# A change to a kernel

A Trainium2 kernel in raw Bass. Each change is traced through the code before it is run; then its result is given, and at the end why.

## The inputs

From the reference program:

~~~python
D_MODEL = 1024
BATCH = 1
SEQ = 1024
DEPTH = 2
MIX_WIDTH = D_MODEL
A_WIDTH = MIX_WIDTH // 2
B_WIDTH = MIX_WIDTH - A_WIDTH
A_HEADS = 8
A_HEAD_DIM = A_WIDTH // A_HEADS
B_HEADS = 8
CHUNK = 128
CONV_WIDTH = 3
IN_COLS = 2 * A_WIDTH + 3 * B_WIDTH
POOL_WINDOWS = (2, 4, 8, 16)
POOL_GROUPS = len(POOL_WINDOWS)
POOL_GROUP_DIM = D_MODEL // POOL_GROUPS
N_GROUPS = 4
EXPERTS_PER_GROUP = 8
N_EXPERTS = N_GROUPS * EXPERTS_PER_GROUP
TOP_K = 2
D_EXPERT = D_MODEL // 2
DISPATCH_BLOCK = 128
EPS = 1e-6
N_EVEN = (DEPTH + 1) // 2
N_ODD = DEPTH // 2
kernel_name = "hybrid_sgu_conv_pool_hmoe_adaln"
_drawn_inputs = setup_inputs
def setup_inputs(seed: int = 0) -> dict:
    key = jax.random.key(seed)
    ks = jax.random.split(key, 24)
    D = D_MODEL
    def nrm(k, shape, scale):
        return jax.random.normal(k, shape, jnp.float32) * scale
    gate_offset = jnp.concatenate([jnp.zeros((2 * D,), jnp.float32), jnp.ones((D,), jnp.float32),
                                   jnp.zeros((2 * D,), jnp.float32), jnp.ones((D,), jnp.float32)])
    return {
        "x": nrm(ks[0], (BATCH, SEQ, D), 1.0),
        "c": nrm(ks[1], (BATCH, D), 1.0),
        "w_ada": nrm(ks[2], (DEPTH, D, 6 * D), 0.25 * D ** -0.5),
        "b_ada": nrm(ks[3], (DEPTH, 6 * D), 0.02) + gate_offset,
        "norm_mix_g": 1.0 + nrm(ks[4], (DEPTH, D), 0.02),
        "norm_ffn_g": 1.0 + nrm(ks[5], (DEPTH, D), 0.02),
        "w_in_even": nrm(ks[6], (N_EVEN, D, IN_COLS), D ** -0.5),
        "sgu_norm_g": 1.0 + nrm(ks[7], (N_EVEN, A_WIDTH), 0.02),
        "w_spatial": nrm(ks[8], (N_EVEN, A_HEADS, CHUNK, CHUNK), CHUNK ** -0.5),
        "b_spatial": 1.0 + nrm(ks[9], (N_EVEN, A_HEADS, CHUNK), 0.02),
        "conv_w": nrm(ks[10], (N_EVEN, CONV_WIDTH, B_WIDTH), CONV_WIDTH ** -0.5),
        "w_out_even": nrm(ks[11], (N_EVEN, MIX_WIDTH, D), MIX_WIDTH ** -0.5),
        "w_pool": nrm(ks[12], (N_ODD, POOL_GROUPS, POOL_GROUP_DIM, POOL_GROUP_DIM), POOL_GROUP_DIM ** -0.5),
        "pool_scale": 1.0 + nrm(ks[13], (N_ODD, D), 0.02),
        "w_group_router": nrm(ks[14], (DEPTH, D, N_GROUPS), D ** -0.5),
        "b_group_router": nrm(ks[15], (DEPTH, N_GROUPS), 0.01),
        "w_expert_router": nrm(ks[16], (DEPTH, D, N_EXPERTS), D ** -0.5),
        "b_expert_router": nrm(ks[17], (DEPTH, N_EXPERTS), 0.01),
        "moe_w_gate": nrm(ks[18], (DEPTH, N_EXPERTS, D, D_EXPERT), D ** -0.5),
        "moe_w_up": nrm(ks[19], (DEPTH, N_EXPERTS, D, D_EXPERT), D ** -0.5),
        "moe_w_down": nrm(ks[20], (DEPTH, N_EXPERTS, D_EXPERT, D), D_EXPERT ** -0.5),
        "final_norm_g": 1.0 + nrm(ks[21], (D,), 0.02),
    }
def setup_inputs(seed=0):
    import zlib
    import numpy as np
    out = dict(_drawn_inputs(seed))
    spreads = {}
    factors = {'sgu_norm_g': 8.575,
     'pool_scale': 10.155,
     'b_group_router': 26.301,
     'b_expert_router': 11.318,
     'final_norm_g': 7.581,
     'norm_ffn_g': 3.132,
     'b_spatial': 4.304}
    for name, (base, spread) in spreads.items():
        noise = np.random.default_rng([zlib.crc32(name.encode()), seed]).standard_normal(out[name].shape)
        drawn = base * np.exp(spread * noise) if base else spread * noise
        out[name] = __import__('jax').numpy.asarray(drawn.astype(out[name].dtype))
    for name, factor in factors.items():
        out[name] = (out[name] * factor).astype(out[name].dtype)
    return out
~~~

## The kernel

This version passes the check below. Parts that the changes do not touch are left out, as marked.

~~~python
import concourse.bass as bass
from concourse import mybir
from contextlib import ExitStack
class Chain:
    def __init__(self, engine, sem):
        self.engine, self.sem, self.count, self.index = engine, sem, 0, None
    def value(self):
        return self.count if self.index is None else self.index * self.per + self.count
    def link(self, ins):
        self.count += 1
        ins.then_inc(self.sem, 1)
        self.engine.wait_ge(self.sem, self.value())
# ... lines 13 to 17 left out
def hybrid_trunk(nc, x, c, w_ada, b_ada, norm_mix_g, norm_ffn_g, w_in_even, sgu_norm_g, w_spatial,
# ... lines 19 to 23 left out
    P = 128
    S, D = x.shape[1], x.shape[2]
    NT, KD = S // P, D // P
    LAYERS = w_ada.shape[0]
    A = D // 2
    KA = A // P
    HEADS = w_spatial.shape[1]
    HD = A // HEADS
    NG, NE = w_group_router.shape[2], w_expert_router.shape[2]
    EG = NE // NG
    FE = moe_w_gate.shape[3]
    KF = FE // P
# ... lines 36 to 46 left out
    CH = 512
    HALF = D // 2
    assert NT == KD == 8 and LAYERS == 2 and P == w_spatial.shape[2] and CH == FE == A
    NMOD = 6
    SH_M, SC_M, G_M, SH_F, SC_F, G_F = range(NMOD)
# ... lines 52 to 66 left out
    with ctx:
        KB = 1024
# ... lines 69 to 71 left out
        Z0 = W0 + 96 * KB
# ... lines 73 to 78 left out
        def at(name, shape, off, dt=F32):
            return nc.alloc_sbuf_tensor_at(name, shape, dt, offset=off)
# ... lines 81 to 88 left out
        xr = at("x_rows", [P, NT, D], X0)
        SLOT = 16 * KB
        SA, SB_, SC, SD, SE, SF = [W0 + i * SLOT for i in range(6)]
# ... lines 92 to 94 left out
        high = [at(f"unit_high{k}", [P, UNIT], SE + 8 * KB * k, F32R) for k in range(len(KINDS))]
        gate_x = at("extra_gate_w", [P, KD, FE], SE)
# ... lines 97 to 103 stand in the diff
        cond = [at(f"cond_w{q}", [P, D], X0 + (16 + 4 * q) * KB) for q in range(CONDS)]
        gain_in = at("gain_row_in", [1, D], T0 + 8 * KB)
        row_kept = at("mod_row", [1, D], T0 + 4 * KB)
        PARTS = [(0, m) for m in range(2, NMOD)] + [(1, m) for m in range(NMOD)]
# ... lines 108 to 110 left out
        GAINED = [n for n, q in enumerate(PARTS) if q in GAIN_OF]
        STORED = [n for n, q in enumerate(PARTS) if q not in ((0, G_M), (0, G_F))]
        PART_BEHIND = {4 + 9 * n // 4: n for n in range(len(PARTS))}
        hT = at("h_columns", [P, KD, S], H0)
        h_lo = at("h_columns_low", [P, KD, S], H0, F32R)
        h_hi = at("h_columns_high", [P, KD, S], SA, F32R)
        RING, HRING = 4, 2
        HI0 = SF + 8 * KB
        piece = [at(f"in_w{q}", [P, KD, P], SC + 4 * q * KB) for q in range(RING)]
        piece_lo = [at(f"in_w_low{q}", [P, KD, P], SC + 4 * q * KB, F32R) for q in range(RING)]
        piece_hi = [at(f"in_w_high{q}", [P, KD, P], HI0 + 4 * q * KB, F32R) for q in range(HRING)]
        PIECES = 4 * KA
# ... lines 123 to 128 left out
        out_parts = [at("out_w0", [P, 4, D], SC), at("out_w4", [P, 2, D], HI0),
                     at("out_w6", [P, 1, D], SD + 4 * KB), at("out_w7", [P, 1, D], T0)]
        out_w = [part[:, q, :] for part, n in zip(out_parts, (4, 2, 1, 1)) for q in range(n)]
        low_parts = [at(f"out_w_low{i}", [P, n, D], o, F32R)
                     for i, (n, o) in enumerate(((4, SC), (2, HI0), (1, SD + 4 * KB), (1, T0)))]
        out_lo = [part[:, q, :] for part, n in zip(low_parts, (4, 2, 1, 1)) for q in range(n)]
# ... lines 135 to 139 left out
        wsT = at("spatial_wT", [P, HEADS, P], Z0)
        bsp = at("spatial_bias", [P, KA, P], SD)
        gv = at("sgu_gain", [P, A], SD + 2 * KB)
        conv_t = at("conv_out", [P, S], T0)
        v_sq = at("v_squares", [P, A], T0 + 4 * KB)
# ... lines 145 to 150 stand in the diff
        b_ffn = [at("ffn_shift_row0", [P, D], H0 + 28 * KB), at("ffn_shift_row1", [P, D], H0 + 12 * KB)]
        tmp_row = [at("modulate_tmp0", [P, D], T0 + 8 * KB), at("modulate_tmp1", [P, D], H0 + 16 * KB)]
        YB = 4
        y_in = [at(f"y_in{s}", [P, 2, D], SE + 8 * s * KB) for s in range(YB)]
# ... lines 155 to 160 left out
        xn = [at(f"xn{s}", [P, D], Z0 + 4 * KB * s) for s in range(2)]
        hTt = [at(f"h_tile_columns{s}", [P, KD, P], Z0 + (8 + 4 * s) * KB) for s in range(2)]
# ... lines 163 to 198 left out
        before = routing("tiles_before", [P, NT + 1, NE])
# ... lines 200 to 218 left out
        ident = small("ident", [P, P])
        ones = small("ones", [P, P])
        lower = small("strictly_before", [P, P])
        vec_rows = at("vector_rows", [P, P], T0)
        vec = small("vector_columns", [P, 64])
        c_e = small("c_exp", [P, KD])
        c_act = small("c_act", [P, KD])
        mod_c = small("mod_columns", [P, 2, KD])
        a_m = small("a_mix", [P, KD])
# ... lines 228 to 235 left out
        X_IN, N_FFN0, N_MIX1, N_FFN1, N_FINAL = range(5)
        ss = small("sum_squares", [P, 5, NT])
        sd = small("root_mean_square", [P, 5, NT])
        rstd = small("rstd", [P, 5, NT])
# ... lines 240 to 251 left out
        eid_f = routing("extra_expert_f", [1, XB + 2])
        extra = [small(f"extra_experts{l}", [1, XB + 2], I32) for l in range(LAYERS)]
# ... lines 254 to 260 stand in the diff
        BANK = [ps[:, i * CH:(i + 1) * CH] for i in range(8)]
# ... lines 262 to 268 stand in the diff
        vec_loaded, const_loaded = sem("vec_loaded"), sem("const_loaded")
        x_loaded = [sem(f"x_loaded{i}") for i in range(4)]
        bias_loaded = [sem(f"bias_loaded{q}") for q in range(2)]
        cond0_loaded = [sem(f"cond0_loaded{q}") for q in range(4)]
        cond_loaded = [sem(f"cond_loaded{q}") for q in range(CONDS)]
        gain_loaded = sem("gain_loaded")
        piece_loaded = [sem(f"piece_loaded{q}") for q in range(RING)]
# ... lines 276 to 283 left out
        consts = sem("consts")
        bands_ready = sem("bands_ready")
# ... lines 286 to 298 stand in the diff
        ws_T, ws_kept, ws_masked = sem("ws_T"), sem("ws_kept"), sem("ws_masked")
        v_done, v_sq_done, v_rs_half, v_ready = sem("v_done"), sem("v_sq_done"), sem("v_rs_half"), sem("v_ready")
# ... lines 301 to 322 left out
        mixed1_done, x_mixed1 = sem("mixed1_done"), sem("x_mixed1")
        out_ready, out_stored = sem("out_ready"), sem("out_stored")
# ... lines 325 to 332 stand in the diff
            return PIECES + 3 + q
        def mix_high(t):
            return PIECES + 2 + (KD + t if t else 0)
        def mix_low(t):
            return PIECES + 2 + (len(LOW_BY_POOL) + t if t else 0)
        def mix_tile(part, t):
            return (yaT if part == 0 else ybT)[:, :, t * P:(t + 1) * P]
        def load_piece(queue, w):
            at_col = col["cbux"[w // KA]] * A + w % KA * P
            queue.dma_start(piece[w % RING][:, :, :], inv[:, :, at_col:at_col + P])\
                 .then_inc(piece_loaded[w % RING], 16)
        @block.sync
# ... lines 345 to 362 stand in the diff
            def part_loads(n):
                l, m = PARTS[n]
                if n >= 2:
                    sp.wait_ge(cond_used, KD * (n - 1))
                sp.dma_start(bias[n % 2][0:1, :], b_ada[l:l + 1, m * D:(m + 1) * D]).then_inc(bias_loaded[n % 2], 16)
                for k in range(KD):
                    if KD * n + k >= CONDS:
                        sp.wait_ge(cond_used, KD * n + k - CONDS + 1)
                    sp.dma_start(cond[k % CONDS][:, :],
                                 w_ada[l].rearrange("(k p) n -> k p n", p=P)[k, :, m * D:(m + 1) * D])\
                      .then_inc(cond_loaded[k % CONDS], 16)
            for l in range(LAYERS):
                sp.dma_start(r_w[l][:, :, 0:NG],
                             w_group_router[l].rearrange("(p k) n -> p k n", p=P)).then_inc(const_loaded, 16)
                sp.dma_start(r_w[l][:, :, NG:NR],
# ... lines 378 to 384 stand in the diff
            sp.dma_start(v_w[:, :, :], inv[:, :, col["v"] * A:(col["v"] + 1) * A]).then_inc(v_loaded, 16)
# ... lines 386 to 390 left out
            sp.wait_ge(proj_done, 8 * KA)
            sp.wait_ge(conv_done, 1)
            ow = w_out_even[0].rearrange("(k p) n -> p k n", p=P)
            for part, q0, n in zip(out_parts, (0, 4, 6, 7), (4, 2, 1, 1)):
                sp.dma_start(part[:, :, :], ow[:, q0:q0 + n, :]).then_inc(out_w_loaded, 16)
# ... lines 396 to 399 left out
            for i in range(4):
                sp.dma_start(xr[:, 2 * i:2 * i + 2, :], xv[:, 2 * i:2 * i + 2, :]).then_inc(x_loaded[i], 16)
            def load_unit(i):
# ... lines 403 to 406 left out
                if kind[0] == "D":
                    src = moe_w_down[l, e].rearrange("(p h k) d -> h p (k d)", p=P, h=2)
                else:
                    src = (moe_w_gate if kind[0] == "G" else moe_w_up)[l, e].rearrange("(p h k) f -> h p (k f)", p=P, h=2)
                sp.dma_start(raw[i % SLOTS][:, :], src[h]).then_inc(unit_loaded[i % SLOTS], 16)
# ... lines 412 to 448 left out
            for dst, src in ((a1b, SC_M), (b1b, SH_M)):
                sp.dma_start(dst[:, :], mod_dram[1][src].partition_broadcast(P)).then_inc(rows1_loaded, 16)
            for dst, src in ((a_ffn[1], SC_F), (b_ffn[1], SH_F)):
                sp.dma_start(dst[:, :], mod_dram[1][src].partition_broadcast(P)).then_inc(ffn1_loaded, 16)
# ... lines 453 to 472 left out
        def _(pool):
# ... lines 474 to 476 left out
            def note(ins, chain=pool_chain):
                made[0] += 1
# ... lines 479 to 485 stand in the diff
            note(g.memset(eps[:, :], EPS))
# ... lines 487 to 495 left out
            note(g.affine_select(out=ident[:, :], in_=ident[:, :], compare_op=ALU.not_equal, fill=1.0,
                                 base=0, pattern=[[-1, P]], channel_multiplier=1))
            note(g.affine_select(out=lower[:, :], in_=lower[:, :], compare_op=ALU.is_ge, fill=0.0,
# ... lines 499 to 505 stand in the diff
            g.sem_inc(acc_init, 1)
            def piece_low(w):
# ... lines 508 to 518 stand in the diff
            pool.wait_ge(ws_kept, 1)
            g.affine_select(out=wsT[:, :, :], in_=wsT[:, :, :], compare_op=ALU.is_ge, fill=0.0, base=0,
# ... lines 521 to 525 left out
            def tile_low(t):
                pool.wait_ge(w_high, mix_high(t))
                for part in range(2):
                    half = slice(part * KA, (part + 1) * KA)
                    last = g.tensor_tensor(y_lo[t % 2][:, half, :], mix_tile(part, t),
                                           y_hi[t % 2][:, half, :].bitcast(F32), ALU.subtract)
                last.then_inc(w_low, 1)
            tile_low(0)
            for q in LOW_BY_POOL:
                pool.wait_ge(w_high, out_high(q))
                g.tensor_tensor(out_lo[q], out_w[q], out_hi[:, q, :].bitcast(F32), ALU.subtract).then_inc(w_low, 1)
# ... lines 537 to 539 left out
            def bands():
# ... lines 541 to 567 left out
                g.sem_inc(bands_ready, 1)
            def gather_rows(l, index, dst, done):
                g.sem_inc(transfers, 1)
# ... lines 571 to 573 left out
            def scatter_rows(l, index, src, done):
                g.sem_inc(transfers, 1)
                g.indirect_dma_start(out=y_dram[l],
                                     out_offset=bass.IndirectOffsetOnAxis(ap=index, axis=0),
                                     in_=src[:, :], in_offset=None,
                                     bounds_check=last_assignment, oob_is_err=False).then_inc(done, 16)
# ... lines 580 to 588 left out
            for l in range(LAYERS):
# ... lines 590 to 613 left out
                with pool.If(count > 0):
                    g.sem_inc(m["free"], 1)
                    with pool.Fori(0, XB) as j:
                        with pool.If(j < count):
# ... lines 618 to 622 left out
                            g.sem_inc(m["free"], 1)
                g.sem_inc(moe_done, 1)
        @block.scalar
        def _(act):
            a = nc.scalar
            ch = Chain(act, act_chain)
            def root(which, t0, t1):
                return a.activation(sd[:, which, t0:t1], ss[:, which, t0:t1], ACT.Sqrt, bias=eps[:, :], scale=1.0 / D)
# ... lines 631 to 658 stand in the diff
            def part_row(n):
                l, m = PARTS[n]
# ... lines 661 to 665 left out
                else:
                    act.wait_ge(part_summed, n + 1)
                    if l == 0 and m in (G_M, G_F):
                        a.activation(grow[0 if m == G_M else 1][:, :], ROWS[n % 2], ACT.Copy).then_inc(row_out, 1)
                        return
                    act.wait_ge(row_stored, 16 * STORED.index(n)) if STORED.index(n) else None
                    a.activation(row_kept[0:1, :], ROWS[n % 2][0:1, :], ACT.Copy).then_inc(row_out, 1)
                    act.wait_ge(row_out, n + 1)
# ... lines 674 to 692 stand in the diff
                if u == 8 * KA - 4:
                    act.wait_ge(v_loaded, 16)
                    a.activation(v_hi[:, :, :], v_w[:, :, :], ACT.Copy).then_inc(w_high, 1)
            act.wait_ge(ws_T, 1)
            act.wait_ge(conv_done, 1)
            a.activation(wsT[:, :, :], PT.rearrange("p (k q) -> p k q", q=P), ACT.Copy).then_inc(ws_kept, 1)
            act.wait_ge(row_stored, 16 * len(STORED))
            def entry_squares(l, t):
# ... lines 701 to 710 left out
                root(which, t, t + 1).then_inc(n_ss, 1)
            def columns(dst, src):
                return a.activation(dst[:, :, :], src.rearrange("p (k q) -> p k q", q=P), ACT.Copy)
            def entry_columns(l, t):
# ... lines 715 to 718 left out
                columns(hTt[t % 2], PT).then_inc(n_T_kept, 1)
            for k in range(NT):
# ... lines 721 to 723 left out
                a.activation(v_sq[:, :], BANK[k % 2], ACT.Square).then_inc(v_sq_done, 1)
# ... lines 725 to 727 left out
                a.activation(vsd[:, :], vss[:, :], ACT.Sqrt, bias=eps[:, :], scale=1.0 / HD).then_inc(v_rs_half, 1)
# ... lines 729 to 737 left out
            for q in range(KD):
                a.activation(out_hi[:, q, :], out_w[q], ACT.Copy).then_inc(w_high, 1)
# ... lines 740 to 768 left out
            def moe(l):
# ... lines 770 to 797 left out
                with act.If(count > 0):
                    with act.Fori(0, XB) as j:
                        with act.If(j < count):
                            act.wait_ge(m["pe"], 4 * j + 1)
                            columns(xT_x, PT).then_inc(m["act"], 1)
                            act.wait_ge(m["pe"], 4 * j + 2)
                            a.activation(sig[:, :], BANK[0], ACT.Silu).then_inc(m["act"], 1)
# ... lines 805 to 808 left out
            for k in range(NT + 4):
                if k < NT:
                    act.wait_ge(combined, k + 1)
                    ch.link(a.activation(y_in[k % YB][:, 1, :], xr[:, k, :], ACT.Square,
                                         accum_out=ss[:, N_MIX1, k:k + 1]))
                    root(N_MIX1, k, k + 1).then_inc(c_ss, 1)
# ... lines 815 to 829 left out
            for k in range(NT + 2):
                if k < NT:
                    act.wait_ge(combined, NT + k + 1)
                    ch.link(a.activation(y_in[k % YB][:, 1, :], xr[:, k, :], ACT.Square,
                                         accum_out=ss[:, N_FINAL, k:k + 1]))
                    root(N_FINAL, k, k + 1).then_inc(c_ss, 1)
                if k >= 2:
                    act.wait_ge(out_ready, k - 1)
                    act.dma_start(outv[:, k - 2, :], xr[:, k - 2, :]).then_inc(out_stored, 16)
        @block.vector
        def _(dve):
            v = nc.vector
            ch = Chain(dve, dve_chain)
# ... lines 843 to 880 stand in the diff
                if STORED.index(n):
                    dve.wait_ge(row_stored, 16 * STORED.index(n))
                v.scalar_tensor_tensor(out=row_kept[0:1, :], in0=ROWS[n % 2][0:1, :], scalar=GAIN_OF[PARTS[n]][1],
                                       in1=gain_in[0:1, :], op0=ALU.add, op1=ALU.mult).then_inc(row_out, 1)
            def part_sum(n):
# ... lines 886 to 890 left out
                for k in range(KD):
                    dve.wait_ge(cond_loaded[k % CONDS], n * 32 + 16 * (k // CONDS + 1))
                    ch.link(v.scalar_tensor_tensor(out=acc[n % 2][:, :], in0=cond[k % CONDS][:, :],
                                                   scalar=c_act[:, k:k + 1],
                                                   in1=acc[n % 2][:, :] if k else bias[n % 2][:, :],
                                                   op0=ALU.mult, op1=ALU.add))
                    v.sem_inc(cond_used, 1)
                v.sem_inc(acc_ready, 1)
# ... lines 899 to 911 left out
            dve.wait_ge(proj_kept, 6 * KA)
            dve.wait_ge(row_stored, 16 * len(STORED))
            for m in range(KA):
                for half in range(2):
                    u = 6 * KA + 2 * m + half
                    dve.wait_ge(proj_done, u + 1)
                    part = zT[:, m, half * CH:(half + 1) * CH]
                    v.tensor_tensor(part, BANK[u % 4], part, ALU.mult).then_inc(z_kept, 1)
                dve.wait_ge(z_kept, 2 * m + 2)
                conv(m)
            v.sem_inc(conv_done, 1)
            def v_norm(t):
                dve.wait_ge(v_sq_done, t + 1)
                v.tensor_reduce(out=vss[:, :], in_=v_sq[:, :].rearrange("p (h d) -> p h d", d=HD),
                                axis=AX.X, op=ALU.add).then_inc(v_ms_ready, 1)
# ... lines 927 to 930 left out
                dst = v_n[t % 2][:, :].rearrange("p (h d) -> p h d", d=HD)
# ... lines 932 to 1106 left out
            def moe(l):
# ... lines 1108 to 1147 left out
                with dve.If(count > 0):
                    xch = Chain(dve, m["chain"])
                    with dve.Fori(0, XB) as j:
                        with dve.If(j < count):
# ... lines 1152 to 1156 left out
                            v.sem_inc(m["dve"], 1)
# ... lines 1158 to 1160 left out
                            v.scalar_tensor_tensor(out=y_o[1][:, :], in0=PA[1], scalar=gate_c[:, :],
                                                   in1=grow[1][:, :], op0=ALU.mult, op1=ALU.mult).then_inc(m["dve"], 1)
            def combine(l, t):
                dve.wait_ge(y_in_loaded[t % YB], 16 * ((l * NT + t) // YB + 1))
                ch.link(v.tensor_tensor(xr[:, t, :], xr[:, t, :], y_in[t % YB][:, 0, :], ALU.add))
                v.tensor_tensor(xr[:, t, :], xr[:, t, :], y_in[t % YB][:, 1, :], ALU.add).then_inc(combined, 1)
            moe(0)
            dve.wait_ge(rows1_loaded, 16 * 3)
            for k in range(NT + 3):
                if k < NT:
                    combine(0, k)
                if 0 <= k - 1 < NT:
# ... lines 1173 to 1180 left out
                    v.tensor_tensor(h_r[t % 2][:, :], h_r[t % 2][:, :], b1b[:, :], ALU.add).then_inc(h_ready, 1)
                if 0 <= k - 3:
                    entry_rows(1, k - 3)
                if 0 <= k - 2 < NT:
# ... lines 1185 to 1188 left out
                    v.tensor_tensor(xr[:, t, :], xr[:, t, :], tmp, ALU.add).then_inc(x_mixed1, 1)
            moe(1)
            dve.wait_ge(final_loaded, 16)
            for k in range(NT + 1):
                if k < NT:
                    combine(1, k)
                if k >= 1:
                    t = k - 1
                    dve.wait_ge(c_ss, NT + t + 1)
                    ch.link(v.reciprocal(rstd[:, N_FINAL, t:t + 1], sd[:, N_FINAL, t:t + 1]))
                    v.scalar_tensor_tensor(out=xr[:, t, :], in0=xr[:, t, :], scalar=rstd[:, N_FINAL, t:t + 1],
                                           in1=grow[0][:, :], op0=ALU.mult, op1=ALU.mult).then_inc(out_ready, 1)
        @block.tensor
        def _(pe):
            mm = nc.tensor.matmul
            def rows_to_columns(dst, src):
                for k in range(KD):
# ... lines 1206 to 1228 stand in the diff
                    pe.wait_ge(row_out, n - 1)
                if n < 2:
                    pe.wait_ge(mod_ready0, 1)
                for half in range(2):
# ... lines 1233 to 1263 stand in the diff
                last = nc.tensor.transpose(PT[:, h * P:(h + 1) * P], ws_raw[:, h, :], ident[:, :])
            last.then_inc(ws_T, 1)
            def entry_T(l, t):
# ... lines 1267 to 1270 left out
                rows_to_columns(PT, xn[t % 2]).then_inc(n_T, 1)
            def entry_logits(l, t):
                pe.wait_ge(n_T_kept, l * NT + t + 1)
                for k in range(KD):
                    last = mm(PL[:, t * NR:(t + 1) * NR], hTt[t % 2][:, k, :], r_w[l][:, k, :],
                              start=k == 0, stop=k == KD - 1)
                last.then_inc(logit_done, 1)
            pe.wait_ge(w_low, PIECES + 1)
            pe.wait_ge(z_kept, 2 * KA)
# ... lines 1280 to 1302 left out
            for k in range(NT + 3):
                if k < NT:
                    pe.wait_ge(w_low, mix_low(k))
                    if k >= 2:
                        pe.wait_ge(x_mixed, k - 1)
                    for half in range(2):
                        dst, cols = PA[1 - k % 2][:, half * CH:(half + 1) * CH], slice(half * CH, (half + 1) * CH)
                        for q in range(KD):
                            if k == 0 and half == 0:
                                if q in LOW_BY_POOL:
                                    pe.wait_ge(w_low, mix_low(0) + LOW_BY_POOL.index(q) + 1)
# ... lines 1314 to 1332 left out
            def gate_unit(n, kind):
                i, k = AT[n, kind], KINDS.index(kind)
                dst, h = BANK[0 if kind[0] == "G" else 1], int(kind[1])
                pe.wait_ge(unit_low, i + 1)
                for j in range(KD // 2):
                    q, cols = h * (KD // 2) + j, slice(j * FE, (j + 1) * FE)
# ... lines 1339 to 1342 left out
            def down_unit(n, kind):
                i, k, h = AT[n, kind], KINDS.index(kind), int(kind[1])
                pe.wait_ge(unit_low, i + 1)
                for half in range(2):
                    for j in range(KF // 2):
                        q, cols = h * (KF // 2) + j, slice(j * D + half * CH, j * D + (half + 1) * CH)
# ... lines 1349 to 1429 left out
            for k in range(NT + 5):
                if 0 <= k - 1 < NT:
# ... lines 1432 to 1435 left out
                    for q in range(KD):
                        g = q // 2
                        part = PA[0][:, q * P:(q + 1) * P]
# ... lines 1439 to 1477 left out
~~~

## The check

Each version is built for the chip and then run in the instruction-level simulator with its race detector on. The run must end, and the outputs must be finite and agree with the reference within bounds. A version can fail by a data race, a semaphore race, a deadlock, NaN or inf, wrong values, a read of memory that it has not written, or a refusal by the build. The simulator fills memory that was never written with NaN and refuses most reads of bytes that still belong to an earlier tile. The race detector takes semaphore waits and drains, with what follows from them, as order. Queue order serves between TensorE's matmuls and transposes, except in the row-tile case below; on another engine it does not order a compute instruction's write after an earlier compute instruction's read, whatever the distance. It also counts as data races, when nothing orders them, two engines on one PSUM bank and 32-partition quadrant, reads included; two matmuls from different row tiles of one tiling mode into one bank and quadrant; and two Pool instructions in which different Q7 cores both read or both write the same 16 partitions, the cores being counted from each operand's start partition. A wait on an engine's compute instruction covers its earlier compute instructions. Most reads of SBUF or PSUM bytes last written under another tensor's name are refused, padding included.

## Change 1, to the kernel above

~~~diff
--- before.py
+++ after.py
@@ -97,7 +97,7 @@
         up_x = at("extra_up_w", [P, KD, FE], SF)
         down_x = at("extra_down_w", [P, KF, D], Z0)
         acc0 = at("cond_acc0", [P, 2 * D], SF)
-        cond0 = [at(f"cond0_w{q}", [P, 2, D], SD + q * 8 * KB) for q in range(4)]
+        cond0 = [at(f"cond0_w{q}", [P, 2 * D], SD + q * 8 * KB) for q in range(4)]
         acc = [at(f"cond_acc{q}", [P, D], X0 + 4 * q * KB) for q in range(2)]
         bias = [at(f"cond_bias{q}", [P, D], X0 + (8 + 4 * q) * KB) for q in range(2)]
         CONDS = 4
@@ -145,6 +145,7 @@
         v_n = [at(f"v_normed{s}", [P, A], T0 + (6 + 2 * s) * KB) for s in range(2)]
         gated = at("gate_tmp", [P, KA * P], T0 + 10 * KB)
         res_t = at("residual_tmp", [P, D], T0 + 12 * KB)
+        x_sq = at("x_squares", [P, D], Z0)
         a1b = at("scale_row1", [P, D], H0)
         b1b = at("shift_row1", [P, D], H0 + 4 * KB)
         a_ffn = [at("ffn_scale_row0", [P, D], H0 + 24 * KB), at("ffn_scale_row1", [P, D], H0 + 8 * KB)]
@@ -254,7 +255,8 @@
         inv_count = small("inverse_counts", [P, REACH])
         vg_mix = vec[:, 0:KD]
         vc = vec[:, KD:2 * KD]
-        NVEC = 2 * KD + 3 * KA
+        NVEC = 2 * KD + 3 * KA + 2 * KD
+        b_col = vec[:, 2 * KD + 3 * KA:NVEC].rearrange("p (m k) -> p m k", k=KD)
         def conv_col(k, m):
             return vec[:, 2 * KD + k * KA + m:2 * KD + k * KA + m + 1]
         ps = ctx.enter_context(nc.psum_tensor("ps", [P, 8 * CH], F32))
@@ -262,7 +264,14 @@
         PA = [ps[:, 0:D], ps[:, D:2 * D]]
         PT = ps[:, 4 * CH:6 * CH]
         ROWS = [PT, ps[:, 6 * CH:8 * CH]]
+        PC = BANK[0]
+        GROUPS = NT // 2
         PM = BANK[6]
+        def x_cols(t, k):
+            return BANK[4 + k // 2][:, (k % 2) * 2 * P + (t % 2) * P:(k % 2) * 2 * P + (t % 2 + 1) * P]
+        def group_cols(k):
+            return BANK[4 + k // 2][:, (k % 2) * 2 * P:(k % 2 + 1) * 2 * P]
+        ORDER = [(0, 0), (1, 0), (0, 1), (1, 1)] + [(w, half) for w in range(2, PIECES) for half in range(2)]
         PL = BANK[7]
         def sem(name):
             return ctx.enter_context(nc.semaphore(name))
@@ -286,13 +295,13 @@
         dve_chain, act_chain, pool_chain = sem("dve_chain"), sem("act_chain"), sem("pool_chain")
         vec_T, vec_ready, c_exp_ready = sem("vec_T"), sem("vec_ready"), sem("c_exp_ready")
         acc_init = sem("acc_init")
-        cond0_used, cond_used = sem("cond0_used"), sem("cond_used")
+        cond_used = sem("cond_used")
         acc0_ready, acc_ready, part_summed = sem("acc0_ready"), sem("acc_ready"), sem("part_summed")
         mod_cols0, mod_ready0 = sem("mod_cols0"), sem("mod_ready0")
         row_out, row_stored = sem("row_out"), sem("row_stored")
         x_ss, x_rstd, x_normed = sem("x_ss"), sem("x_rstd"), sem("x_normed")
-        x_T, x_T_kept = sem("x_T"), sem("x_T_kept")
-        h_act, h_dve, h_pool = sem("h_act"), sem("h_dve"), sem("h_pool")
+        x_T = sem("x_T")
+        h_act, h_dve, h_low = sem("h_act"), sem("h_dve"), sem("h_low")
         w_high, w_low, out_low = sem("w_high"), sem("w_low"), sem("out_low")
         proj_done, proj_kept, z_kept = sem("proj_done"), sem("proj_kept"), sem("z_kept")
         conv_done = sem("conv_done")
@@ -325,8 +334,6 @@
         block = ctx.enter_context(nc.Block())
         def bc(ap, shape):
             return ap.to_broadcast(shape)
-        def h_made(k):
-            return k + (k + 1) // 2 + 1
         inv = w_in_even[0].rearrange("(k p) n -> p k n", p=P)
         col = {"u": 0, "v": 1, "b": 2, "c": 3, "x": 4}
         def out_high(q):
@@ -345,18 +352,17 @@
         def _(sp):
             sp.dma_start(vec_rows[0:KD, :], norm_mix_g[0].rearrange("(m p) -> m p", p=P)).then_inc(vec_loaded, 16)
             sp.dma_start(vec_rows[KD:2 * KD, :], c[0].rearrange("(m p) -> m p", p=P)).then_inc(vec_loaded, 16)
-            sp.dma_start(vec_rows[2 * KD:NVEC, :],
+            sp.dma_start(vec_rows[2 * KD:2 * KD + 3 * KA, :],
                          conv_w[0].rearrange("k (m p) -> (k m) p", p=P)).then_inc(vec_loaded, 16)
+            sp.dma_start(vec_rows[2 * KD + 3 * KA:NVEC, :],
+                         b_ada[0, 0:2 * D].rearrange("(m p) -> m p", p=P)).then_inc(vec_loaded, 16)
+            ada0 = w_ada[0].rearrange("(k p) n -> k p n", p=P)
+            for k in range(KD):
+                if k >= 4:
+                    sp.wait_ge(acc0_ready, k - 3)
+                sp.dma_start(cond0[k % 4][:, :], ada0[k, :, 0:2 * D]).then_inc(cond0_loaded[k % 4], 16)
             for i in range(4):
                 sp.dma_start(xr[:, 2 * i:2 * i + 2, :], xv[:, 2 * i:2 * i + 2, :]).then_inc(x_loaded[i], 16)
-            sp.wait_ge(acc_init, 1)
-            sp.dma_start(acc0[0:1, :], b_ada[0:1, 0:2 * D]).then_inc(cond0_loaded[0], 16)
-            ada0 = w_ada[0].rearrange("(k p) n -> p k n", p=P)
-            for q in range(4):
-                sp.dma_start(cond0[q][:, :, :], ada0[:, 2 * q:2 * q + 2, 0:D]).then_inc(cond0_loaded[q], 16)
-            for q in range(4):
-                sp.wait_ge(cond0_used, q + 1)
-                sp.dma_start(cond0[q][:, :, :], ada0[:, 2 * q:2 * q + 2, D:2 * D]).then_inc(cond0_loaded[q], 16)
             for w in range(RING):
                 load_piece(sp, w)
             sp.dma_start(ws_raw[:, :, :], w_spatial[0].rearrange("h t s -> t h s")).then_inc(ws_loaded, 16)
@@ -378,7 +384,8 @@
                              w_expert_router[l].rearrange("(p k) n -> p k n", p=P)).then_inc(const_loaded, 16)
                 sp.dma_start(r_b[l][:, 0:NG], b_group_router[l].partition_broadcast(P)).then_inc(const_loaded, 16)
                 sp.dma_start(r_b[l][:, NG:NR], b_expert_router[l].partition_broadcast(P)).then_inc(const_loaded, 16)
-            sp.wait_ge(acc_init, 2)
+            sp.wait_ge(acc_init, 1)
+            sp.wait_ge(x_T, GROUPS)
             for n in range(len(PARTS)):
                 part_loads(n)
             sp.wait_ge(part_summed, len(PARTS))
@@ -479,7 +486,6 @@
                 ins.then_inc(chain, 1)
             def settle():
                 pool.wait_ge(pool_chain, made[0])
-            g.memset(acc0[:, :], 0.0).then_inc(acc_init, 1)
             note(g.memset(ident[:, :], 0.0))
             note(g.memset(ones[:, :], 1.0))
             note(g.memset(lower[:, :], 1.0))
@@ -499,7 +505,7 @@
                                  base=-1, pattern=[[1, P]], channel_multiplier=-1))
             settle()
             g.sem_inc(consts, 1)
-            pool.wait_ge(x_T, NT)
+            pool.wait_ge(x_T, 2)
             for q in range(2):
                 note(g.memset(bias[q][:, :], 0.0))
             settle()
@@ -508,11 +514,7 @@
                 pool.wait_ge(w_high, w + 1)
                 g.tensor_tensor(piece_lo[w % RING][:, :, :], piece[w % RING][:, :, :],
                                 piece_hi[w % HRING][:, :, :].bitcast(F32), ALU.subtract).then_inc(w_low, 1)
-            piece_low(0)
-            for k in range(1, KD, 2):
-                pool.wait_ge(h_dve, h_made(k))
-                g.tensor_tensor(h_lo[:, k, :], hT[:, k, :], h_hi[:, k, :].bitcast(F32), ALU.subtract).then_inc(h_pool, 1)
-            for w in range(1, PIECES):
+            for w in range(PIECES):
                 piece_low(w)
             pool.wait_ge(w_high, PIECES + 1)
             g.tensor_tensor(v_lo[:, :, :], v_w[:, :, :], v_hi[:, :, :].bitcast(F32), ALU.subtract).then_inc(w_low, 1)
@@ -631,28 +633,38 @@
             act.wait_ge(vec_ready, 1)
             a.activation(c_e[:, :], vc, ACT.Exp, scale=-1.0).then_inc(c_exp_ready, 1)
             act.wait_ge(consts, 1)
-            for t in range(NT):
-                act.wait_ge(x_loaded[t // 2], 16)
-                ch.link(a.activation(hT[:, t, :], xr[:, t, :], ACT.Square, accum_out=ss[:, X_IN, t:t + 1]))
-            root(X_IN, 0, NT).then_inc(x_ss, 1)
-            act.wait_ge(x_rstd, 1)
-            for t in range(NT):
-                a.activation(xr[:, t, :], xr[:, t, :], ACT.Copy, scale=rstd[:, X_IN, t:t + 1]).then_inc(x_normed, 1)
-            for t in range(NT):
-                act.wait_ge(x_T, t + 1)
-                src = PT if t % 2 == 0 else PA[1]
-                a.activation(hT[:, :, t * P:(t + 1) * P], src.rearrange("p (k q) -> p k q", q=P), ACT.Copy)\
-                 .then_inc(x_T_kept, 1)
-            act.wait_ge(x_T_kept, NT)
+            def x_squares(i):
+                act.wait_ge(x_loaded[i], 16)
+                for t in (2 * i, 2 * i + 1):
+                    ch.link(a.activation(x_sq[:, :], xr[:, t, :], ACT.Square, accum_out=ss[:, X_IN, t:t + 1]))
+                root(X_IN, 2 * i, 2 * i + 2).then_inc(x_ss, 1)
+            def h_high(g):
+                cols = slice(2 * g * P, 2 * (g + 1) * P)
+                act.wait_ge(x_T, g + 1)
+                if g == 0:
+                    act.wait_ge(mod_ready0, 1)
+                for b in range(KD // 2):
+                    for k in (2 * b, 2 * b + 1):
+                        last = a.activation(h_hi[:, k, cols], group_cols(k), ACT.Identity, scale=a_m[:, k:k + 1],
+                                            bias=mod_c[:, SH_M, k:k + 1])
+                    if b % 2:
+                        for k in (2 * b, 2 * b + 1):
+                            last = a.activation(hT[:, k, cols], group_cols(k), ACT.Identity, scale=a_m[:, k:k + 1],
+                                                bias=mod_c[:, SH_M, k:k + 1])
+                    last.then_inc(h_act, 1)
             def piece_high(w):
                 act.wait_ge(piece_loaded[w % RING], 16 * (w // RING + 1))
                 a.activation(piece_hi[w % HRING][:, :, :], piece[w % RING][:, :, :], ACT.Copy).then_inc(w_high, 1)
-            act.wait_ge(mod_ready0, 1)
+            x_squares(0)
+            x_squares(1)
+            h_high(0)
+            x_squares(2)
+            h_high(1)
+            x_squares(3)
             piece_high(0)
-            for k in range(KD):
-                a.activation(h_hi[:, k, :], hT[:, k, :], ACT.Identity, scale=a_m[:, k:k + 1],
-                             bias=mod_c[:, SH_M, k:k + 1]).then_inc(h_act, 1)
             piece_high(1)
+            h_high(2)
+            h_high(3)
             def load_gain(i):
                 src = GAIN_OF[PARTS[GAINED[i]]][0]
                 act.dma_start(gain_in[0:1, :], src).then_inc(gain_loaded, 16)
@@ -674,19 +686,18 @@
                 act.dma_start(mod_dram[l][m:m + 1, :], row_kept[0:1, :]).then_inc(row_stored, 16)
             load_gain(0)
             dst = (zT, ybT, yaT)
-            for u in range(8 * KA):
-                m, half = u % (2 * KA) // 2, u % 2
+            for u, (w, half) in enumerate(ORDER):
                 if u < 6 * KA:
                     act.wait_ge(proj_done, u + 1)
-                    a.activation(dst[u // (2 * KA)][:, m, half * CH:(half + 1) * CH], BANK[u % 4], ACT.Copy)\
+                    a.activation(dst[w // KA][:, w % KA, half * CH:(half + 1) * CH], BANK[u % 4], ACT.Copy)\
                      .then_inc(proj_kept, 1)
                 if half:
                     act.wait_ge(proj_done, u + 1)
-                    if u // 2 + RING < PIECES:
-                        act.wait_ge(w_low, u // 2 + 1)
-                        load_piece(act, u // 2 + RING)
-                    if u // 2 + HRING < PIECES:
-                        piece_high(u // 2 + HRING)
+                    if w + RING < PIECES:
+                        act.wait_ge(w_low, w + 1)
+                        load_piece(act, w + RING)
+                    if w + HRING < PIECES:
+                        piece_high(w + HRING)
                 n = PART_BEHIND.get(u)
                 if n is not None:
                     part_row(n)
@@ -843,38 +854,51 @@
             dve.wait_ge(consts, 1)
             ch.link(v.reciprocal(inv_count[:, :], inv_count[:, :]))
             dve.wait_ge(vec_T, 1)
-            v.tensor_copy(vec[:, 0:NVEC], PM[:, 0:NVEC]).then_inc(vec_ready, 1)
+            v.tensor_copy(vec[:, 0:NVEC], PC[:, 0:NVEC]).then_inc(vec_ready, 1)
             dve.wait_ge(c_exp_ready, 1)
             ch.link(v.tensor_scalar(c_e[:, :], c_e[:, :], 1.0, None, ALU.add))
             ch.link(v.reciprocal(c_e[:, :], c_e[:, :]))
             ch.link(v.tensor_tensor(c_act[:, :], c_e[:, :], vc, ALU.mult))
-            for j in range(2):
-                part = acc0[:, j * D:(j + 1) * D]
-                for q in range(4):
-                    if j == 0 and q == 1:
-                        dve.wait_ge(x_ss, 1)
-                        v.reciprocal(rstd[:, X_IN, :], sd[:, X_IN, :]).then_inc(x_rstd, 1)
-                    dve.wait_ge(cond0_loaded[q], 16 * j + (16 if q else 32))
-                    for i in range(2):
-                        ch.link(v.scalar_tensor_tensor(out=part, in0=cond0[q][:, i, :],
-                                                       scalar=c_act[:, 2 * q + i:2 * q + i + 1],
-                                                       in1=part, op0=ALU.mult, op1=ALU.add))
-                    v.sem_inc(cond0_used, 1)
-                v.sem_inc(acc0_ready, 1)
+            def x_rows(i):
+                dve.wait_ge(x_ss, i + 1)
+                ch.link(v.reciprocal(rstd[:, X_IN, 2 * i:2 * i + 2], sd[:, X_IN, 2 * i:2 * i + 2]))
+                for t in (2 * i, 2 * i + 1):
+                    v.tensor_scalar(xr[:, t, :], xr[:, t, :], rstd[:, X_IN, t:t + 1], None, ALU.mult).then_inc(x_normed, 1)
+            def h_rest(g):
+                cols = slice(2 * g * P, 2 * (g + 1) * P)
+                for b in range(KD // 2):
+                    dve.wait_ge(h_act, 4 * g + b + 1)
+                    ks = (2 * b, 2 * b + 1)
+                    if b % 2 == 0:
+                        for k in ks:
+                            v.tensor_scalar(hT[:, k, cols], group_cols(k), a_m[:, k:k + 1], mod_c[:, SH_M, k:k + 1],
+                                            ALU.mult, ALU.add).then_inc(h_dve, 1)
+                    for k in ks:
+                        if b % 2 == 0:
+                            dve.wait_ge(h_dve, 4 * g + b + k % 2 + 1)
+                        v.tensor_tensor(h_lo[:, k, cols], hT[:, k, cols], h_hi[:, k, cols].bitcast(F32), ALU.subtract)\
+                         .then_inc(h_low, 1)
+            for k in range(KD):
+                dve.wait_ge(cond0_loaded[k % 4], 16 * (k // 4 + 1))
+                if k == 0:
+                    v.tensor_scalar(acc0[:, :], cond0[0][:, :], c_act[:, 0:1], None, ALU.mult).then_inc(acc0_ready, 1)
+                else:
+                    dve.wait_ge(acc0_ready, k)
+                    v.scalar_tensor_tensor(out=acc0[:, :], in0=cond0[k % 4][:, :], scalar=c_act[:, k:k + 1],
+                                           in1=acc0[:, :], op0=ALU.mult, op1=ALU.add).then_inc(acc0_ready, 1)
+            x_rows(0)
             dve.wait_ge(mod_cols0, 1)
-            ch.link(v.tensor_copy(mod_c[:, :, :], PM[:, 0:2 * KD].rearrange("p (m k) -> p m k", k=KD)))
+            ch.link(v.tensor_tensor(mod_c[:, :, :], PC[:, 0:2 * KD].rearrange("p (m k) -> p m k", k=KD), b_col, ALU.add))
             ch.link(v.scalar_tensor_tensor(out=a_m[:, :], in0=mod_c[:, SC_M, :], scalar=1.0, in1=vg_mix,
                                            op0=ALU.add, op1=ALU.mult))
             v.sem_inc(mod_ready0, 1)
-            dve.wait_ge(x_T_kept, NT)
-            for k in range(KD):
-                dve.wait_ge(h_act, k + 1)
-                v.tensor_scalar(hT[:, k, :], hT[:, k, :], a_m[:, k:k + 1], mod_c[:, SH_M, k:k + 1],
-                                ALU.mult, ALU.add).then_inc(h_dve, 1)
-                if k % 2 == 0:
-                    dve.wait_ge(h_dve, h_made(k))
-                    v.tensor_tensor(h_lo[:, k, :], hT[:, k, :], h_hi[:, k, :].bitcast(F32), ALU.subtract)\
-                     .then_inc(h_dve, 1)
+            x_rows(1)
+            h_rest(0)
+            x_rows(2)
+            h_rest(1)
+            x_rows(3)
+            h_rest(2)
+            h_rest(3)
             def gained_row(n):
                 i = GAINED.index(n)
                 dve.wait_ge(gain_loaded, 16 * (i + 1))
@@ -1206,23 +1230,27 @@
                     last = nc.tensor.transpose(dst[:, k * P:(k + 1) * P], src[:, k * P:(k + 1) * P], ident[:, :])
                 return last
             pe.wait_ge(consts, 1)
-            pe.wait_ge(vec_loaded, 16 * 3)
-            nc.tensor.transpose(PM[:, 0:NVEC], vec_rows[0:NVEC, :], ident[0:NVEC, 0:NVEC]).then_inc(vec_T, 1)
-            for t in range(NT):
-                pe.wait_ge(x_normed, t + 1)
-                if t >= 2:
-                    pe.wait_ge(x_T_kept, t - 1)
-                rows_to_columns(PT if t % 2 == 0 else PA[1], xr[:, t, :]).then_inc(x_T, 1)
-            def to_columns(col, rows_):
-                for k in range(KD):
-                    last = mm(PM[:, col * KD + k:col * KD + k + 1], rows_[:, k * P:(k + 1) * P], ones[:, 0:1],
-                              start=True, stop=True)
-                return last
+            pe.wait_ge(vec_loaded, 16 * 4)
+            nc.tensor.transpose(PC[:, 0:NVEC], vec_rows[0:NVEC, :], ident[0:NVEC, 0:NVEC]).then_inc(vec_T, 1)
+            def x_columns(g):
+                for t in (2 * g, 2 * g + 1):
+                    pe.wait_ge(x_normed, t + 1)
+                    for k in range(KD):
+                        if g and t % 2 == 0 and k % 2 == 0:
+                            b = k // 2
+                            pe.wait_ge(h_act, 4 * (g - 1) + b + 1)
+                            if b % 2 == 0:
+                                pe.wait_ge(h_dve, 4 * (g - 1) + b + 2)
+                        last = nc.tensor.transpose(x_cols(t, k), xr[:, t, k * P:(k + 1) * P], ident[:, :])
+                last.then_inc(x_T, 1)
+            x_columns(0)
             pe.wait_ge(vec_ready, 1)
-            for m in range(2):
-                pe.wait_ge(acc0_ready, m + 1)
-                last = to_columns(m, acc0[:, m * D:(m + 1) * D])
+            pe.wait_ge(acc0_ready, KD)
+            for m in range(2 * KD):
+                last = mm(PC[:, m:m + 1], acc0[:, m * P:(m + 1) * P], ones[:, 0:1], start=True, stop=True)
             last.then_inc(mod_cols0, 1)
+            x_columns(1)
+            x_columns(2)
             def sum_part(n):
                 pe.wait_ge(acc_ready, n + 1)
                 if n >= 2:
@@ -1233,31 +1261,28 @@
                     last = mm(ROWS[n % 2][:, half * CH:(half + 1) * CH], ones[:, :],
                               acc[n % 2][:, half * CH:(half + 1) * CH], start=True, stop=True)
                 last.then_inc(part_summed, 1)
-            def project(w):
+            def project(u):
+                w, half = ORDER[u]
                 pe.wait_ge(w_low, w + 1)
-                for half in range(2):
-                    u = 2 * w + half
-                    if u >= 4:
-                        done = u - 3
-                        pe.wait_ge(*((proj_kept, done) if done <= 6 * KA else (z_kept, done - 6 * KA)))
-                    tokens = slice(half * CH, (half + 1) * CH)
-                    for k in range(KD):
-                        if u == 0:
-                            if k % 2:
-                                pe.wait_ge(h_pool, k // 2 + 1)
-                            else:
-                                pe.wait_ge(h_dve, h_made(k) + 1)
-                        w_hi, w_lo = piece_hi[w % HRING][:, k, :], piece_lo[w % RING][:, k, :]
-                        mm(BANK[u % 4], w_hi, h_hi[:, k, tokens], start=k == 0, stop=False)
-                        mm(BANK[u % 4], w_hi, h_lo[:, k, tokens], start=False, stop=False)
-                        last = mm(BANK[u % 4], w_lo, h_hi[:, k, tokens], start=False, stop=k == KD - 1)
-                    last.then_inc(proj_done, 1)
-                    if u in PART_BEHIND:
-                        sum_part(PART_BEHIND[u])
-            pe.wait_ge(x_T_kept, NT)
+                if u >= 4:
+                    done = u - 3
+                    pe.wait_ge(*((proj_kept, done) if done <= 6 * KA else (z_kept, done - 6 * KA)))
+                tokens = slice(half * CH, (half + 1) * CH)
+                for k in range(KD):
+                    if u in (0, 2):
+                        pe.wait_ge(h_low, (2 * half + 1) * KD + k + 1)
+                    w_hi, w_lo = piece_hi[w % HRING][:, k, :], piece_lo[w % RING][:, k, :]
+                    mm(BANK[u % 4], w_hi, h_hi[:, k, tokens], start=k == 0, stop=False)
+                    mm(BANK[u % 4], w_hi, h_lo[:, k, tokens], start=False, stop=False)
+                    last = mm(BANK[u % 4], w_lo, h_hi[:, k, tokens], start=False, stop=k == KD - 1)
+                last.then_inc(proj_done, 1)
+                if u in PART_BEHIND:
+                    sum_part(PART_BEHIND[u])
             pe.wait_ge(mod_ready0, 1)
-            for w in range(PIECES):
-                project(w)
+            for u in range(2 * PIECES):
+                if u == 1:
+                    x_columns(3)
+                project(u)
             pe.wait_ge(ws_loaded, 16)
             pe.wait_ge(row_out, len(PARTS))
             for h in range(HEADS):
~~~

### Trace

1. The hunks, in order.
   - `cond0` becomes four `[P, 2 * D]` buffers at SD + 8q KB. `x_sq` is a new 4 KB buffer at Z0.
   - `NVEC` goes from 28 to 44, with the view `b_col`.
   - `PC` = bank 0. `x_cols` and `group_cols` use banks 4 to 7. `ORDER` is new.
   - `cond0_used`, `x_T_kept`, `h_pool` and `h_made` go; `h_low` comes.
   - SP: a fourth vector load, cond0 loads before x, and part loads behind `acc_init` 1 and `x_T` 4.
   - Pool: no acc0 memset, `x_T` 2 before the bias memset, no h work.
   - ACT: `x_squares`, `h_high`, and evacuation by `ORDER`.
   - DVE: acc0 as an 8-step chain, `x_rows`, `h_rest`.
   - PE: vectors and modulation in bank 0, `x_columns`, `project(u)`.

2. Vector columns. Rows 0–7, 8–15, 16–27 and 28–43 are filled by four DMAs, and PE waits 16*4 = 64, the full sum. `vec` has 64 columns, so 44 fit. `b_ada[0, 0:2*D]` gives 16 rows; column 28+m holds entries m*128+p, and `b_col` reads them as (m k), with shift in 0–7 and scale in 8–15. SH_M = 0 and SC_M = 1 agree with that.

3. acc0. k = 0 uses `tensor_scalar` as a plain write, so the removed memset leaves no unwritten operand. For k = 1..7 DVE waits `acc0_ready` k before the in-place step. SP reloads slot k%4 after `acc0_ready >= k-3`; for k = 4 that is 1, the instruction that read slot 0; for k = 7 it is 4, slot 3. The waits on `cond0_loaded` are 16 then 32, and the second DMA is issued only after DVE passed the first wait. No circular wait: DVE needs only loads 0–3 to reach 4. The buffers are 8 KB each, ending at SF, where acc0 takes 8 KB; `piece_hi` starts at SF+8 KB.

4. Modulation columns. `mm(PC[:, m:m+1], acc0[:, m*P:(m+1)*P], ones[:, 0:1])` sums partitions for m = 0..15. PE waits `vec_ready` (DVE has read bank 0) and `acc0_ready` 8. Each has `start=True`; the Trainium skill's PSUM page says such a matmul clears bits, not data, so earlier columns keep their values. DVE adds `b_col` with one PSUM input, which is legal. `project(0)` rewrites bank 0 only after `mod_ready0`.

5. Is x overwritten while in use? `x_squares(i)` reads tiles 2i and 2i+1. `x_ss` sits on the root behind linked squares, and DVE waits i+1 before normalising in place. Pool's bias memset covers X0+8 to X0+16 KB, tiles 2 and 3, and waits for `x_T` 2, the end of group 1's transposes, which themselves followed `x_normed` 4. SP's loads into bias and cond (tiles 2 to 7) wait for `x_T` 4. DVE writes acc (tiles 0 and 1) after `cond_loaded`, which follows `x_T` 4. All closed.

6. `x_sq` at Z0. Each Square is linked and waited before the next, so writes there are ordered. Nothing reads it. Early DMA loads target other printed places except `ws_raw`, `r_w` and `r_b`, whose addresses are left out; `wsT`, the transposed copy of `ws_raw`, is at Z0 only after conv, so no printed line puts `ws_raw` there.

7. Banks 4–7, counts. Bank 4+b holds k = 2b and 2b+1, each 256 columns. Per group `h_act` rises 4 and `h_dve` rises 4 (b = 0 and b = 2, two each).
   - Group 1, b = 0: PE waits `h_act` 1, `h_dve` 2. b = 1: `h_act` 2. b = 2: `h_act` 3, `h_dve` 4. b = 3: `h_act` 4.
   - Group 3, b = 2: `h_act` 11, `h_dve` 12, exactly the end of group 2's reads of bank 6.
   
   For odd b, DVE does not read PSUM at all; hT comes from ACT. For even b, DVE reads bank 4+b only after ACT's `h_act` for it, when ACT is on another bank. ACT returns to that bank only after the next `x_T`, behind PE's waits on DVE. The two engines never meet in a bank.

8. `h_rest`. For b = 0 the subtraction waits `h_dve` 4g+1 and 4g+2; for b = 2, 4g+3 and 4g+4. That orders the read of hT and the overlaid `h_lo` write. For odd b, `h_act` on the last of four activations covers both h_hi and hT. Every hT element is read under its own name before `h_lo` replaces it.

9. `project`. `h_low` rises 8 per group. u = 0 (w 0, half 0) waits 9..16: group 0 whole and group 1 up to k, tokens 0–511. u = 1 uses the same half. u = 2 waits 25..32: groups 2 and 3. u = 3 follows. The first `sum_part` at u = 4 writes banks 4–5 after PE saw `h_low` 32, which also covers ACT's last read.

10. Is there a ring hazard from `ORDER`? ACT at u = 2 has w = 0, half 1: `proj_done` 3 covers both uses of piece 0 (u = 0 and 2), and `w_low` 1 covers Pool's read. It then loads piece 4 into slot 0 and writes `piece_hi[0]` for piece 2. u = 3 does the same for piece 1. From u = 4 the order is the old one; the last u = 31 is (15, 1). ACT's evacuation uses bank u%4 and destination w, and PE waits `proj_kept` u-3 up to u = 27, then `z_kept` u-27. The row/part points start at u = 4, unaffected.

11. Could it deadlock? ACT: squares 0, 1, high 0, squares 2, high 1, squares 3, pieces 0, 1, high 2, 3. DVE: rows 0, mod, rows 1, rest 0, rows 2, rest 1, rows 3, rest 2, 3. PE: columns 0, mod, 1, 2, project 0, columns 3.
    - High 0 needs columns 0, which needs rows 0 and squares 0.
    - Columns 1 needs rows 1 and rest 0, free after high 0.
    - Columns 2 needs rows 2 (squares 3rd call, after high 0) and rest 1.
    - project 0 needs `h_low` 16 and `w_low` 1; Pool passed `x_T` 2, and ACT issues piece 0 before high 2.
    - Columns 3 needs high 2 and rest 2, which need `x_T` 3, given before project 0.
    - SP issued pieces before its `x_T` 4 wait.
    
    Every wait has an earlier source.

12. ACT now takes its first pieces without waiting on `mod_ready0`. `piece_hi` at SF+8 KB misses acc0, and the pieces at SC miss cond0. A later rewrite of `vec_rows` at T0 is safe behind SP's `acc0_ready` 4, which implies `vec_T`.

13. Weighing. No fault was found. The riskiest access is PE's refill of banks 4 to 7 beside ACT and DVE; `pe.wait_ge(h_dve, 4 * (g - 1) + b + 2)` with the `h_act` wait closes it. What remains is left-out placement, such as `ws_raw`, and uses of removed names in unseen lines. The forecast is that the version passes.

Verdict before the run: it passes the check (chance of passing: 86 in 100).

### Result

The version passed the check. It also gave the right result on a Trainium2 chip.

## Why change 1 passed

A near version failed with a data race:

~~~text
RaceCondition: Single-core race (core 0)
WRITE(y_in0_140) without proper synchronization with prior op READ(cond0_w2_78) which is DVE instruction #12, but this WRITE is only synchronized with DVE instructions through #9.
[cut]
~~~

From that version to this one:

~~~diff
--- before.py
+++ after.py
@@ -146,4 +146,5 @@
         gated = at("gate_tmp", [P, KA * P], T0 + 10 * KB)
         res_t = at("residual_tmp", [P, D], T0 + 12 * KB)
+        x_sq = at("x_squares", [P, D], Z0)
         a1b = at("scale_row1", [P, D], H0)
         b1b = at("shift_row1", [P, D], H0 + 4 * KB)
@@ -385,4 +386,5 @@
                 sp.dma_start(r_b[l][:, NG:NR], b_expert_router[l].partition_broadcast(P)).then_inc(const_loaded, 16)
             sp.wait_ge(acc_init, 1)
+            sp.wait_ge(x_T, GROUPS)
             for n in range(len(PARTS)):
                 part_loads(n)
@@ -504,5 +506,5 @@
             settle()
             g.sem_inc(consts, 1)
-            pool.wait_ge(x_T, GROUPS)
+            pool.wait_ge(x_T, 2)
             for q in range(2):
                 note(g.memset(bias[q][:, :], 0.0))
@@ -635,5 +637,5 @@
                 act.wait_ge(x_loaded[i], 16)
                 for t in (2 * i, 2 * i + 1):
-                    ch.link(a.activation(y_in[0][:, 0, :], xr[:, t, :], ACT.Square, accum_out=ss[:, X_IN, t:t + 1]))
+                    ch.link(a.activation(x_sq[:, :], xr[:, t, :], ACT.Square, accum_out=ss[:, X_IN, t:t + 1]))
                 root(X_IN, 2 * i, 2 * i + 2).then_inc(x_ss, 1)
             def h_high(g):
~~~

The easiest place to break is the scratch that ACT's `x_squares` writes while DVE is still building `acc0`. The line that keeps it right is `x_sq = at("x_squares", [P, D], Z0)`.

The near version wrote the squares to `y_in[0][:, 0, :]`, at SE. `cond0[2]` starts at SD + 16 KB, which is SE, since a slot is 16 KB. The message names exactly this pair: WRITE(y_in0) against READ(cond0_w2).

ACT's only wait on others before the first Square, besides `vec_ready` and `consts`, is `x_loaded[i]`. SP issues the x loads after `sp.wait_ge(acc0_ready, k - 3)` with k = 7, so `x_loaded` implies only `acc0_ready` 4, the steps k = 0..3. Slot 2 is read at k = 2 and again at k = 6. Instructions #9 and #12 in the message fit k = 3 and k = 6, three apart (likely; the numbering is not printed).

Z0 is W0 + 96 KB, beyond `cond0` (SD to SF) and `acc0` (SF to SF + 8 KB). The message decides the near case; the addresses and waits come from the code. The other lines that differ keep order: SP now waits for all `x_T` itself, because Pool waits only for 2 before its memset of tiles 2 and 3.

The trace in hindsight. The forecast was right. Steps 3 and 6 carry the place that matters: `cond0` ends at SF and `x_sq` sits at Z0. Neither asks what overlaps ACT's scratch during the second use of a `cond0` slot, and step 13 ranks the refill of banks 4 to 7 as riskiest instead.

Step 12 is false: "ACT now takes its first pieces without waiting on `mod_ready0`". ACT calls `h_high(0)` before `piece_high(0)`, and that call runs `act.wait_ge(mod_ready0, 1)`.

The counts in steps 7 to 10 recount correctly. The placement of `ws_raw` in step 6 rested on left-out lines; the passing run settles it for the checker.

To carry over. When loads are reordered so that two phases overlap, compare the byte range of every throwaway output with the staging buffers still being read, and count how many steps of the reader the writer's waits cover, the second use of each ring slot included.
